# A change to a kernel

A Trainium2 kernel in raw Bass. Each change is traced through the code before it is run; then its result is given, and at the end why.

## The inputs

From the reference program:

~~~python
D_MODEL = 1024
BATCH = 1
SEQ = 512
DEPTH = 2
CHUNK = 64
N_MIXERS = 2
N_RWKV = (DEPTH + 1) // 2
N_MLSTM = DEPTH // 2
EPS = 1e-6
NEG = -1e30
RW_HEAD = 64
RW_HEADS = D_MODEL // RW_HEAD
LORA_W = 64
LORA_A = 64
LORA_G = 160
RW_SEGS = (D_MODEL, LORA_W, D_MODEL, D_MODEL, LORA_A, LORA_G)
RW_IN = sum(RW_SEGS)
GN_EPS = 64e-5
ML_HEADS = 8
ML_QK = D_MODEL // 2 // ML_HEADS
ML_V = D_MODEL // ML_HEADS
ML_QKW = 2 * ML_HEADS * ML_QK
ML_VW = ML_HEADS * ML_V
ML_IN = ML_QKW + 2 * ML_VW + 2 * ML_HEADS
CONV_W = 4
GATE_CAP = 15.0
D_FF = -(-(8 * D_MODEL) // (3 * 256)) * 256
N_RET_LAYERS = (DEPTH + 1) // 2
N_MLA_LAYERS = DEPTH // 2
ROPE_BASE = 10000.0
NORM_EPS = 1e-6
RET_HEADS = 4
RET_QK_DIM = D_MODEL // RET_HEADS
RET_V_DIM = 2 * RET_QK_DIM
RET_WIDTH = RET_HEADS * RET_V_DIM
RET_CHUNK = 128
MLA_HEADS = 16
MLA_NOPE = 128
MLA_ROPE = 64
MLA_V = 128
Q_LORA = 3 * D_MODEL // 4
KV_LORA = D_MODEL // 4
MLA_WIDTH = MLA_HEADS * MLA_V
Q_BLOCK = 128
PLE_DIM = 256
def setup_inputs(seed=0):
    out = dict(first_inputs(seed))
    for name, value in second_inputs(seed + 1).items():
        if name != "x":
            out[name + "_2"] = value
    return out
def setup_inputs(seed=0):
    import zlib
    import numpy as np
    out = dict(_drawn_inputs(seed))
    spreads = {}
    factors = {'rw_w2': 8.0,
     'rw_a0': 7.294,
     'rw_k_k': 6.302,
     'rw_k_a': 4.843,
     'rw_gn_w': 5.672,
     'rw_gn_b': 7.45,
     'ml_conv_b': 8.0,
     'ml_b_i': 23.401,
     'ml_hn_w': 4.421,
     'post_norm_g_2': 2.753,
     'ret_gn_g_2': 3.352,
     'mla_q_norm_g_2': 5.86,
     'mla_kv_norm_g_2': 3.603}
    for name, (base, spread) in spreads.items():
        noise = np.random.default_rng([zlib.crc32(name.encode()), seed]).standard_normal(out[name].shape)
        drawn = base * np.exp(spread * noise) if base else spread * noise
        out[name] = __import__('jax').numpy.asarray(drawn.astype(out[name].dtype))
    for name, factor in factors.items():
        out[name] = (out[name] * factor).astype(out[name].dtype)
    return out
~~~

## The kernel

This version passes the check below. Parts that the changes do not touch are left out, as marked.

~~~python
from contextlib import ExitStack
import numpy as np
import concourse.bass as bass
from concourse import mybir
F32 = mybir.dt.float32
F32R = mybir.dt.float32r
I32 = mybir.dt.int32
ALU = mybir.AluOpType
ACT = mybir.ActivationFunctionType
AX_X = mybir.AxisListType.X
P = 128
T = 512
D = 1024
KD = D // P
FF = 2816
KF = FF // P
EPS = 1e-6
GN_EPS = 64e-5
SLOT = 2048
SLOTS = 4
SBUF = 229344
LORA, LORA_G = 64, 160
HEAD = 64
ML_HEADS, ML_QK, ML_V, CONV_W, GATE_CAP = 8, 64, 128, 4, 15.0
RET_HEADS, RET_QK, RET_V = 4, 256, 512
MLA_HEADS, NOPE, ROPE, Q_LORA, KV_LORA, PLE = 16, 128, 64, 768, 256, 256
# ... lines 27 to 31 left out
    return out, at_
VEC, VEC_COLS = columns([
    ("ada_b", 96), ("mix", 6 * KD), ("w0", KD), ("a0", KD), ("k_k", KD), ("k_a", KD), ("r_k", KD),
# ... lines 35 to 41 stand in the diff
        self.sem, self.n = sem, 0
    def take(self, k):
        base = self.n
        self.n += k
        return base
# ... lines 47 to 60 left out
class Chip:
    def __init__(self, nc, ctx, io):
        self.nc, self.ctx, self.io = nc, ctx, io
        self.tallies = {}
        self.top = (nc.sbuf_base + 31) // 32 * 32
# ... lines 66 to 70 left out
        self.x_offset = self.top
# ... lines 72 to 74 left out
        self.ring = self.keep("ring", [P, SLOTS, SLOT])
        self.ring_low = self.over("ring_low", [P, SLOTS, SLOT], F32R, ring_offset)
        self.ones = self.keep("ones", [P, P])
        self.ident = self.keep("ident", [P, P])
# ... lines 79 to 85 left out
        self.gn_eps = self.keep("gn_eps", [P, 1])
        self.bank = [ctx.enter_context(nc.psum_tensor(f"bank{n}", [P, 512], F32)) for n in range(8)]
        self.w_full = [self.sem(f"w_full{s}") for s in range(SLOTS)]
# ... lines 89 to 93 left out
        self.w_high = self.over("w_high", [P, 2, SLOT], F32R, self.limit)
# ... lines 95 to 98 left out
    def k(self, name):
        a, b = CONST[name]
        return self.const[:, a:b]
# ... lines 102 to 108 left out
        self.top = self.floor
# ... lines 110 to 117 left out
    def keep(self, name, shape, dt=F32):
        size = 1
        for n in shape[1:]:
            size *= n
        self.names += 1
        t = self.nc.alloc_sbuf_tensor_at(f"{name}_{self.names}", shape, dt, offset=self.top)
        self.top += (size * 4 + 31) // 32 * 32
        assert self.top <= self.limit, (name, self.top)
        return t
    def over(self, name, shape, dt, offset):
        self.names += 1
        return self.nc.alloc_sbuf_tensor_at(f"{name}_{self.names}", shape, dt, offset=offset)
    def keep_pair(self, name, shape):
        offset = self.top
# ... lines 132 to 144 left out
    def keep_warm(self, pe, n):
        for _ in range(n):
            pe.matmul(self.bank[7][:, 0:P], self.ident[:, :], self.ones[:, :], start=True, stop=True)
    def slot(self, b, kt):
        return self.ring[:, b % SLOTS, 0:(SLOT // kt) * kt].rearrange("p (k n) -> p k n", k=kt)
    def wait_block(self, pe, b, i=0):
        pe.wait_ge(self.w_full[b % SLOTS], 16 * (b // SLOTS + 1) + 16 * i)
# ... lines 152 to 157 left out
    def pe_features(self, pe, b0, u0, n, kt, rhs, before=None, split=None):
        cols = 2 * P
        def split_body(i, s):
            split.wait(pe, b0 + s, i)
            self.wait_pair(pe, u0 + s, i)
            parts = split.parts(b0 + s, kt, cols)
# ... lines 164 to 184 left out
    def pe_first(self, pe, b, u, kt, rhs, before, split):
        split.wait(pe, b)
        self.wait_pair(pe, u)
        parts = split.parts(b, kt, 2 * P)
# ... lines 189 to 195 left out
    def pe_tokens(self, pe, b0, u0, n, kt, lhs, before=None, split=None):
        cols = 2 * P
# ... lines 198 to 228 left out
    def pe_long(self, pe, b0, u0, tiles, halves, kt, rhs, before=None, split=None):
        per = 2 * halves
# ... lines 231 to 260 left out
    (w_high, w_low), (x_high, x_low) = parts, moving
# ... lines 262 to 264 left out
class Split:
    def __init__(self, chip, b0, n, offset=None):
        self.c, self.b0, self.prefetched, self.swapped = chip, b0, False, False
        self.high_buf = chip.w_high if offset is None else chip.over("w_high", [P, 2, SLOT], F32R, offset)
        self.rounded, self.rest = (Step(chip, name, n, chip.tally(f"{name}{chip.phase % 2}"))
                                   for name in ("w_rounded", "w_rest"))
    def high(self, act, b, i=0, cols=SLOT, behind=None):
        self.c.wait_block(act, b, i)
        if behind is not None:
            act.wait_ge(self.c.gemm_done, 2 * (behind + 1))
        elif b - self.b0 >= 2 or self.prefetched or not isinstance(i, int):
            act.wait_ge(self.c.gemm_done, 2 * (b - 1) + 8 * i)
        act.activation(self.high_buf[:, b % 2, 0:cols], self.c.ring[:, b % SLOTS, 0:cols], ACT.Copy)\
           .then_inc(self.rounded.sem, 1)
    def place(self, b):
        n = b - self.b0
        return 1 - n if self.swapped and n < 2 else n
    def low(self, pool, b, i=0, cols=SLOT):
        pool.wait_ge(self.rounded.sem, self.rounded.of(self.place(b)) + 4 * i)
        pool.tensor_tensor(self.c.ring_low[:, b % SLOTS, 0:cols], self.c.ring[:, b % SLOTS, 0:cols],
                           self.high_buf[:, b % 2, 0:cols].bitcast(F32), ALU.subtract).then_inc(self.rest.sem, 1)
    def wait(self, pe, b, i=0):
        pe.wait_ge(self.rest.sem, self.rest.of(self.place(b)) + 4 * i)
    def parts(self, b, kt, cols):
        return [a[:, 0:kt * cols].rearrange("p (k n) -> p k n", k=kt)
                for a in (self.high_buf[:, b % 2, :], self.c.ring_low[:, b % SLOTS, :])]
class Norm:
    def __init__(self, chip, src, dst, tiles, gain, shift=None, bank=4, rstd=None, squares=None,
                 high=None, low=None, rooted=False):
        self.rooted = rooted
        self.high, self.low = high, low
        self.sq = squares or dst
        self.c, self.src, self.dst, self.tiles = chip, src, dst, tiles
        self.gain, self.shift, self.bank = gain, shift, chip.bank[bank]
# ... lines 299 to 345 left out
        sem = self.scaled[0] if self.shift or self.high else self.normed[0]
        def rest(k):
            dve.wait_ge(self.rounded[0], self.rounded[1] + k + 1)
            high = self.high(k).bitcast(F32)
            if self.shift:
                dve.scalar_tensor_tensor(out=self.low(k), in0=self.dst(k), scalar=self.shift(k), in1=high,
                                         op0=ALU.add, op1=ALU.subtract).then_inc(self.normed[0], 1)
            else:
                dve.tensor_tensor(self.low(k), self.dst(k), high, ALU.subtract).then_inc(self.normed[0], 1)
# ... lines 355 to 364 left out
    def wait(self, eng, k):
        eng.wait_ge(self.normed[0], self.normed[1] + k + 1)
class Step:
    def __init__(self, chip, name, results, tally=None):
        tally = tally or chip.step_tally()
        self.name, self.sem, self.base = name, tally.sem, tally.take(results)
    def of(self, k):
        return self.base + k + 1
# ... lines 373 to 375 left out
        self.sem = tally.sem
# ... lines 377 to 379 left out
        self.split, self.b0, self.norm = split, b0, norm
        split.prefetched = True
        chip.entries[chip.phase] = self
# ... lines 383 to 385 left out
        self.sq = chip.over("tail_squares", [P, 2, T], F32, offset)
        self.acc = chip.over("tail_sum", [P, T], F32, offset + 8 * T)
        self.cols = chip.over("tail_cols", [P, T // P], F32, offset + 12 * T)
        self.rstd = chip.bank[5]
        self.squared, self.added = Step(chip, "tail_squared", KD), Step(chip, "tail_added", KD - 2)
        self.mean, self.root, self.inverse, self.spread = (Step(chip, "tail_" + n, 1)
                                                           for n in ("mean", "root", "inverse", "spread"))
        chip.tail = self
# ... lines 394 to 447 left out
class RawEntry:
    def __init__(self, chip, split, b0, gain, high, low):
        self.split, self.b0, self.gain, self.high, self.low = split, b0, gain, high, low
        self.rounded, self.rest = (Step(chip, name, KD, chip.tally(f"{name}{chip.phase % 2}"))
                                   for name in ("entry_rounded", "entry_rest"))
        split.prefetched = True
        chip.entries[chip.phase] = self
    def parts(self, k):
        return self.high(k), self.low(k)
    def wait(self, pe, k):
        pe.wait_ge(self.rest.sem, self.rest.of(k))
class RawTail:
# ... lines 460 to 463 left out
        self.sq = chip.over("tail_squares", [P, n, 2, T], F32, offset + 4 * n * T)
        self.squared, self.added = Step(chip, "tail_squared", n * KD), Step(chip, "tail_added", n * (KD - 2))
        self.mean = Step(chip, "tail_mean", n)
        chip.tail = self
    def next(self):
        return self.c.entries[self.phase + 1]
    def tile_scalar(self, act, n):
        nxt, S = self.next(), len(self.scales)
        self.ready(act, n)
        act.activation(nxt.high(n), self.c.x[:, n, :], ACT.Copy, scale=nxt.gain(n)).then_inc(nxt.rounded.sem, 1)
        for i, scale in enumerate(self.scales):
            if n >= 3:
                act.wait_ge(self.added.sem, self.added.of(S * (n - 3) + i))
            act.activation(self.sq[:, i, n % 2, :] if n else self.acc[:, i, :], self.c.x[:, n, :], ACT.Square,
                           scale=scale(n)).then_inc(self.squared.sem, 1)
    def tile_vector(self, dve, n):
        nxt, S = self.next(), len(self.scales)
        dve.wait_ge(nxt.rounded.sem, nxt.rounded.of(n))
        dve.scalar_tensor_tensor(out=nxt.low(n), in0=self.c.x[:, n, :], scalar=nxt.gain(n),
                                 in1=nxt.high(n).bitcast(F32), op0=ALU.mult, op1=ALU.subtract)\
           .then_inc(nxt.rest.sem, 1)
# ... lines 485 to 492 left out
        S = len(self.scales)
# ... lines 494 to 523 left out
CHUNK = 64
NC_ = T // CHUNK
SEGS = ("r", "k", "v", "w", "a", "g")
MIX_ROW = {"r": 0, "w": 1, "k": 2, "v": 3, "a": 4, "g": 5}
class Rwkv:
    def __init__(self, chip):
        size = 4 * KD * T
        self.r_offset, self.k_offset, self.v_offset = chip.top, chip.top + size, chip.top + 2 * size
# ... lines 532 to 534 left out
        self.r, self.k, self.v, self.cum, self.nkk, self.kb = (self.all[:, n, :, :] for n in range(6))
        self.bsum = chip.keep("rw_bsum", [P, T])
        self.sgl = chip.keep("rw_sgl", [P, 2, T])
# ... lines 538 to 546 stand in the diff
    for h in range(2):
        mm = pe.matmul(out[h * HEAD:(h + 1) * HEAD, :], chip.ident[g, col + h:col + h + 1].to_broadcast([32, HEAD]),
                       rows[g, :], start=True, stop=True)
    return mm
def rwkv_project(chip):
    chip.limit = SBUF
# ... lines 553 to 578 left out
    b_wa, b_g, b_l, b_v = (chip.take_blocks(n) for n in (1, 1, 1, 4))
    u_r, u_k, u_wa, u_g, u_l, u_v = (chip.take_groups(n) for n in (4, 4, 1, 1, KD, 4))
    split = Split(chip, b_r, 6, offset=f.cum_offset)
# ... lines 582 to 586 left out
    squared, mean, root, inverse = (Step(chip, "rw_norm", n) for n in (KD, 1, 1, 1))
    unit, shift_mm, shift = Step(chip, "rw_unit", KD), Step(chip, "rw_shift_mm", 4), Step(chip, "rw_shift", 4)
    summed, scale, normed = Step(chip, "rw_summed", 8), Step(chip, "rw_scale", 4), Step(chip, "rw_normed", KD)
    part, mixed = Step(chip, "rw_part", 6 * KD), Step(chip, "rw_mixed", 6 * KD)
    x_rounded, x_rest = Step(chip, "rw_mix_rounded", 3 * KD), Step(chip, "rw_mix_rest", 3 * KD)
    first_done, low = Step(chip, "rw_first_done", 4), Step(chip, "rw_low", 2)
# ... lines 593 to 596 left out
    cum, bsum, bcopy = Step(chip, "rw_cumsum", KD), Step(chip, "rw_bsum", 2), Step(chip, "rw_bsum_copied", 1)
# ... lines 598 to 604 left out
    def tensor(pe):
# ... lines 606 to 630 left out
        parts = [[a[:, n, :].rearrange("p (k n) -> p k n", k=KD) for a in (w_first_high, w_first_low)]
# ... lines 632 to 706 left out
    def scalar(act):
# ... lines 708 to 801 left out
        for n in range(KD):
# ... lines 803 to 808 left out
            act.activation(sigma(n), chip.pair(u)[0][:, :], ACT.Sigmoid,
                           bias=chip.v("w0")[:, n:n + 1]).then_inc(chip.pair_free[u % 2], 1)
            act.activation(f.kb[:, n, :], chip.pair(u)[1][:, :], ACT.Sigmoid,
                           bias=chip.v("a0")[:, n:n + 1]).then_inc(chip.pair_free[u % 2], 1)
# ... lines 813 to 820 left out
    def vector(dve):
# ... lines 822 to 846 left out
        def rest(s, k):
            dve.wait_ge(x_rounded.sem, x_rounded.of(rounds[s] * KD + k))
            dve.tensor_tensor(xs_low[s][:, k, :], raw[s][:, k, :], xs_high[s][:, k, :].bitcast(F32), ALU.subtract)\
               .then_inc(x_rest.sem, 1)
# ... lines 851 to 894 left out
        for n in range(KD):
            evicted(dve, u_l + n, 0)
            dve.tensor_tensor_scan(f.cum[:, n, :], chip.k("chunk_keep"), sigma(n), 0.0, ALU.mult, ALU.add)\
               .then_inc(cum.sem, 1)
# ... lines 899 to 914 left out
    def gpsimd(pool):
        for n in range(2):
            pool.wait_ge(first_rounded.sem, first_rounded.of(n))
            pool.tensor_tensor(w_first_low[:, n, :], w_first[:, n, :], w_first_high[:, n, :].bitcast(F32),
                               ALU.subtract).then_inc(first_rest.sem, 1)
# ... lines 920 to 939 left out
class PerPair:
    def __init__(self, chip, name, per, pairs=KD):
        self.per = per
        self.step = Step(chip, "ch_" + name, per * pairs)
        self.sem = self.step.sem
    def wait(self, eng, p, k=None):
        eng.wait_ge(self.sem, self.step.of(p * self.per + (self.per - 1 if k is None else k)))
def rwkv_chunks(chip):
    f = chip.rwkv
    nc = chip.nc
    NS = 2 * (NC_ // 2)
    half_pairs = KD // 2
    low_top = chip.top
    chip.top = chip.x_offset
    SC = [chip.keep("scores_0", [P, 2, NC_, 3 * CHUNK])]
    bk = chip.keep("keys", [P, NC_, 2 * CHUNK])
    assert chip.top <= chip.x_offset + KD * T * 4
    chip.top = low_top
    SC.append(chip.keep("scores_1", [P, 2, NC_, 3 * CHUNK]))
# ... lines 959 to 975 stand in the diff
        return PerPair(chip, name, n, pairs)
    cleared = Step(chip, "ch_cleared", 3)
    grown, kept, keyed = per("grown", 2), per("kept", 1), per("keyed", 4)
    s_mm, masked = per("s_mm", 4), per("masked", 4)
    bk_mm, bk_out = per("bk_mm", 2), per("bk_out", 2)
    av_mm, a_out, v_out = per("av_mm", 2), per("a_out", 1), per("v_out", 3)
    r_mm, r_out = per("r_mm", 2), per("r_out", 2)
    level = per("level", 4)
# ... lines 984 to 988 left out
    x1_mm, x1_out, y1_mm, y1_out = per("x1_mm", 2), per("x1_out", 2), per("y1_mm", 2), per("y1_out", 2)
    y2_mm, y2_out = per("y2_mm", 2), per("y2_out", 2)
    wu_mm, u_out, w_out = per("wu_mm", 4), per("u_out", 4), per("w_out", 4)
    no_mm, n_out, o_out = per("no_mm", 2), per("n_out", 1), per("o_out", 1)
    gr_mm, g_out, r_add = per("gr_mm", 2), per("g_out", 2), per("r_add", 2)
# ... lines 994 to 1001 stand in the diff
    g1_in, g1_sum = per("g1_in", 16, 2), per("g1_sum", 1, 4)
    ada_in, ada_sum = per("ada_in", 16), per("ada_sum", 2)
    ada_biased, ada_one_plus = Step(chip, "ada_biased", 1), Step(chip, "ada_one_plus", 1)
    def rows(h):
        return slice(64 * h, 64 * h + 64)
    def bank(n, w):
        return chip.bank[n][:, :].rearrange("p (q w) -> p q w", w=w)
    def systems(buf, p):
        return buf[:, p, :].rearrange("p (s n) -> p s n", n=CHUNK)
    def chunk(c):
        return slice(c * CHUNK, (c + 1) * CHUNK)
# ... lines 1013 to 1016 left out
    def tensor(pe):
# ... lines 1018 to 1039 left out
                    mm.then_inc(bk_mm.sem, 1)
        def rows_and_values(p):
            for n in range(4):
# ... lines 1043 to 1052 stand in the diff
            first, second = 4 + 2 * part, 5 + 2 * part
            for n in range(4):
                for par in range(2):
# ... lines 1056 to 1061 left out
        def first_product(q):
            X = XY[q % 2]
            inv_in.wait(pe, q)
            level.wait(pe, q, 1)
# ... lines 1066 to 1071 left out
        def results(q):
# ... lines 1073 to 1076 left out
            if q == KD - 1:
                gated.wait(pe, 1)
# ... lines 1079 to 1082 left out
            if q >= KD - 2:
                gated.wait(pe, 2 * (q - KD + 2))
# ... lines 1085 to 1109 left out
        for p in range(-1, KD + 2):
# ... lines 1111 to 1156 left out
            if B:
                x1_out.wait(pe, q)
                level.wait(pe, q, 3)
# ... lines 1160 to 1188 left out
        for c in range(1, NC_):
            S = (X1, Y1)[(c - 1) % 2]
            for g in range(2):
                u = 2 * c + g
                state.wait(pe, u - 2)
                if c < NC_ - 1:
                    for n in range(half_pairs):
                        for h in range(2):
                            p = half_pairs * g + n
# ... lines 1198 to 1204 stand in the diff
                        p = half_pairs * g + n
                        mm = pe.matmul(bank(2 + g, CHUNK)[rows(h), n, :], S[rows(h), p, :],
                                       f.r[rows(h), p, chunk(c)], start=True, stop=True)
                mm.then_inc(os_mm.sem, 1)
            if c <= 4:
# ... lines 1210 to 1215 stand in the diff
        def grow(p):
            cum = systems(f.cum, p)
# ... lines 1218 to 1220 left out
            act.activation(e[:, :, 1:CHUNK + 1], cum, ACT.Exp, scale=-KAPPA).then_inc(grown.sem, 1)
            act.activation(en[:, :, :], cum, ACT.Exp, scale=KAPPA).then_inc(grown.sem, 1)
            grown.wait(act, p, 0)
            act.activation(ends[:, p, :], e[:, :, CHUNK], ACT.Copy).then_inc(kept.sem, 1)
# ... lines 1225 to 1233 left out
        for p in range(-1, KD + 2):
# ... lines 1235 to 1245 left out
            if C:
# ... lines 1247 to 1260 left out
                act.activation(systems(f.nkk, o), bank(1, CHUNK), ACT.Copy).then_inc(o_out.sem, 1)
# ... lines 1262 to 1269 left out
            if A:
# ... lines 1271 to 1286 left out
                act.activation(V[0:64, 1:NC_:2, :, :], v_[0:64, :, :, :], ACT.Copy).then_inc(v_out.sem, 1)
                act.activation(V[64:P, 2:NC_:2, :, :], v_[64:P, 0:3, :, :], ACT.Copy).then_inc(v_out.sem, 1)
# ... lines 1289 to 1294 left out
            if A:
                for par in range(2):
                    r_mm.wait(act, n, par)
                    act.activation(systems(f.k, n)[rows(par), :, :], bank(1 - par, CHUNK)[rows(par), :, :], ACT.Copy)\
# ... lines 1299 to 1313 stand in the diff
        dve.memset(e[:, :, 0:1], 1.0).then_inc(cleared.sem, 1)
        dve.wait_ge(cleared.sem, cleared.of(2))
# ... lines 1316 to 1391 left out
        def gated_tile(n, first):
            gate_out.wait(dve, n)
            biased.wait(dve, n)
            dve.tensor_tensor(f.v[:, n, :], chip.bank[first + 1][:, :], f.v[:, n, :], ALU.mult).then_inc(gated.sem, 1)
# ... lines 1396 to 1440 left out
                g1_row(3)
        def decay_of(g, c):
# ... lines 1443 to 1448 stand in the diff
        wu_mm.wait(dve, KD - 1)
        for g in range(2):
            dve.tensor_tensor(part(X1, g), f.k[:, half_pairs * g:half_pairs * (g + 1), chunk(0)], decay_of(g, 0),
                              ALU.mult).then_inc(state.sem, 1)
        for c in range(1, NC_ - 1):
            new = (X1, Y1)[c % 2]
            for g in range(2):
                u = 2 * c + g
                base.wait(dve, u - 2)
# ... lines 1458 to 1461 left out
                if c > 1:
                    os_mm.wait(dve, u - 4)
                dve.tensor_tensor(part(new, g), part(Tm, g), decay_of(g, c), ALU.mult).then_inc(state.sem, 1)
# ... lines 1465 to 1474 stand in the diff
            if p >= 2:
                t1_mm.wait(pool, p - 2)
            for n, dst in enumerate((Lm[p % 2], systems(f.kb, p))):
                for par in range(2):
                    pool.tensor_tensor(dst[rows(par), :, :], scores_of(p, par)[:, :, 2 * CHUNK:3 * CHUNK],
                                       chip.k("levels")[rows(par), n * CHUNK:(n + 1) * CHUNK].unsqueeze(1)
                                       .to_broadcast([64, NS, CHUNK]), ALU.mult).then_inc(level.sem, 1)
                    level.wait(pool, p, 2 * n + par)
        o_out.wait(pool, KD - 1)
        r_add.wait(pool, KD - 1)
        for g in range(2):
# ... lines 1486 to 1503 stand in the diff
        r = f.r[:, half_pairs * g:half_pairs * (g + 1), chunk(c)]
        pool.tensor_tensor(r, r, f.nkk[:, half_pairs * g:half_pairs * (g + 1), chunk(c)], ALU.add)\
            .then_inc(summed.sem, 1)
# ... lines 1507 to 1560 left out
        g1_sum.wait(sp, 3)
    diagonal = Step(chip, "ch_diagonal", 1)
    return tensor, scalar, vector, gpsimd, sync
# ... lines 1564 to 1607 stand in the diff
                mm = three(pe, chip.pair(u_o + m // 2)[m % 2][:, :], parts[m // 2], k, slice(m % 2 * P, (m % 2 + 1) * P),
# ... lines 1609 to 1637 stand in the diff
        for n in range(4, KD - 1):
# ... lines 1639 to 1679 stand in the diff
        dve.wait_ge(g1_sum.sem, g1_sum.of(KD // 2 - 1))
        ada_finish(chip, dve, 2 * KD, 3 * KD, ada_biased, ada_one_plus)
        dve.wait_ge(ada_biased.sem, ada_biased.of(0))
        dve.wait_ge(x_back.sem, x_back.landed)
        residual(chip, dve, b_o, u_o, lambda n: chip.mod[:, 16 + n:17 + n], tail)
    chip.floor = chip.base_floor
# ... lines 1686 to 1696 left out
def ffn(chip, layer):
# ... lines 1698 to 1714 left out
    split = Split(chip, b0, KF + 2 * KD)
# ... lines 1716 to 1732 left out
    gated, product = Step(chip, "ffn_gated", KF), Step(chip, "ffn_product", KF)
    rounded, rest = Step(chip, "ffn_rounded", KF), Step(chip, "ffn_rest", KF)
    def tensor(pe):
        chip.pe_first(pe, b0, u0, KD, lambda k: (h_high[:, k, :], h_low[:, k, :]), lambda k: norm.wait(pe, k), split)
        chip.pe_features(pe, b0 + 1, u0 + 1, KF - 1, KD, lambda k: (h_high[:, k, :], h_low[:, k, :]), split=split)
        chip.pe_long(pe, b1, u1, KD, 2, KF // 2, lambda k: (hid_high[:, k, :], hid_low[:, k, :]), split=split,
                     before=lambda k: pe.wait_ge(rest.sem, rest.of(k)))
        tail.tensor(pe)
    def scalar(act):
        def gate(i, s):
            chip.wait_tile(act, b0 + s, 0, i)
            act.activation(silu[:, (u0 + s) % 2, :], chip.pair(u0 + s)[0][:, :], ACT.Silu)\
               .then_inc(gated.sem, 1)
            act.wait_ge(product.sem, product.of(s) + 4 * i)
            act.activation(at(hid_high, 4 * i + s), one(prod[:, s % 2, :]), ACT.Copy).then_inc(rounded.sem, 1)
            split.high(act, b0 + s + 2, i)
# ... lines 1749 to 1817 left out
def mlstm(chip):
# ... lines 1819 to 1821 left out
    W = ML_V + 1
# ... lines 1823 to 1828 left out
    z_low = chip.over("z_low", [P, KD, T], F32R, og_offset)
    m_offset = chip.top
    m_all = chip.keep("m_all", [P, H, T])
    z_high = chip.over("z_high", [P, KD, T], F32R, m_offset)
# ... lines 1833 to 1839 left out
    cols = chip.keep("token_cols", [P, 7, ST, 1])
    rows = chip.keep("gate_rows", [40, 5, T])
# ... lines 1842 to 1850 left out
    b_g, u_g = chip.take_blocks(1), chip.take_groups(1)
    b_v, u_v = chip.take_blocks(4), chip.take_groups(4)
    b_o, u_o = chip.take_blocks(4), chip.take_groups(4)
    b_w, u_w = chip.take_blocks(4), chip.take_groups(4)
    split = Split(chip, b_qk, 17)
# ... lines 1856 to 1858 left out
    gate, gate_v = Step(chip, "ml_gate", 5), Step(chip, "ml_gate_v", 5)
# ... lines 1860 to 1864 left out
    sq, den, power, factor = Step(chip, "ml_sq", ST * H), Step(chip, "ml_den", 5 * H), Step(chip, "ml_pow", 2 * H), \
# ... lines 1866 to 1868 left out
    z_mul, z_rounded, z_ready = Step(chip, "ml_z_product", H), Step(chip, "ml_z_rounded", H), Step(chip, "ml_z", H)
# ... lines 1870 to 1882 left out
        def parts(k):
            return h_high[:, k, :], h_low[:, k, :]
# ... lines 1885 to 2036 left out
        act.activation(lf, lf, ACT.Exp, scale=-GATE_CAP).then_inc(gate.sem, 1)
        act.wait_ge(gate.sem, gate.of(3))
        act.activation(lf, lf, ACT.Ln, bias=chip.ones[32:32 + H, 0:1]).then_inc(gate.sem, 1)
# ... lines 2040 to 2151 left out
        ms, dn, rd, q, root, fac = (cols[:, n, :, :] for n in range(6))
# ... lines 2153 to 2254 left out
    def __init__(self, chip, column, tables_first=False):
        self.chip, self.column = chip, column
# ... lines 2257 to 2294 left out
    def wait(self, eng):
        eng.wait_ge(self.ready.sem, self.ready.of(0))
class Post:
    def __init__(self, chip, y, split, b0, u0):
        self.y, self.split, self.b0, self.u0 = y, split, b0, u0
        chip.post, self.chip, self.phase = self, chip, chip.phase
    def next(self):
        return self.chip.entries[self.phase + 1]
def retention(chip):
    ST, RH = T // P, RET_HEADS
    VT = RET_V // P
# ... lines 2306 to 2309 left out
    z_high = chip.over("z_high", [P, 2 * KD, T], F32R, h_offset)
    z_offset = chip.top
    z = chip.keep("z", [P, 2 * KD, T])
    z_low = chip.over("z_low", [P, 2 * KD, T], F32R, z_offset)
# ... lines 2314 to 2325 left out
    sq = chip.over("o_squared", [P, VT, T], F32, turn_offset)
# ... lines 2327 to 2329 left out
    before = chip.tail
    b_g, u_g = chip.take_blocks(8), chip.take_groups(8)
    heads = [(chip.take_blocks(4), chip.take_groups(4)) for _ in range(RH)]
    b_o, u_o = chip.take_blocks(8), chip.take_groups(4)
    split = Split(chip, b_g, b_o + 8 - b_g)
    entry = RawEntry(chip, split, b_g, lambda n: chip.fold[:, n:n + 1], lambda n: h_high[:, n, :],
                     lambda n: h_low[:, n, :])
    both, roots, inverse = Step(chip, "ret_both", 1), Step(chip, "ret_in_root", 2), Step(chip, "ret_inverse", 2)
    gated, normed, trig = Step(chip, "ret_gated", 16), Step(chip, "ret_normed", KD), Step(chip, "ret_trig", 2)
# ... lines 2339 to 2347 left out
    o_mm, sq_done, ms_mm = Step(chip, "ret_o", RH * VT), Step(chip, "ret_sq", RH * VT), Step(chip, "ret_ms", RH)
# ... lines 2349 to 2753 left out
        def low(k):
            dve.wait_ge(self.rounded.sem, self.rounded.of(k))
            dve.tensor_tensor(self.x_low[:, k, :], x[:, k, :], self.x_high[:, k, :].bitcast(F32), ALU.subtract)\
               .then_inc(self.rest.sem, 1)
# ... lines 2758 to 2767 left out
    def wait(self, pe, k):
        pe.wait_ge(self.rest.sem, self.rest.of(k))
# ... lines 2770 to 2787 left out
        def parts(k):
            return x_high[:, k, :], x_low[:, k, :]
# ... lines 2790 to 2823 left out
def mla(chip):
    ST, H = T // P, MLA_HEADS
    SCALE = float(NOPE + ROPE) ** -0.5
    QT, CT = Q_LORA // P, KV_LORA // P
# ... lines 2828 to 3011 left out
        def gate(n):
            if n % 2:
                split.high(act, b_g + n // 2 + 2, cols=SLOT if n < H - 4 else QT * 2 * P)
            act.wait_ge(gated.sem, gated.of(n))
            act.activation(z[:, n, :], z[:, n, :], ACT.Silu).then_inc(silu.sem, 1)
# ... lines 3017 to 3113 left out
        def gate(n):
            u = u_g + n // 2
            chip.wait_tile(dve, b_g + n // 2, n % 2)
            dve.tensor_tensor(z[:, n, :], chip.pair(u)[n % 2][:, :], rho[:, :], ALU.mult).then_inc(gated.sem, 1)
            dve.wait_ge(gated.sem, gated.of(n))
            dve.sem_inc(chip.pair_free[u % 2], 1)
# ... lines 3120 to 3141 left out
            def rest(n):
                g = u + 1 + n // 2
                dve.wait_ge(raised.sem, raised.of(12 * qt + n))
                if n < 4:
                    dve.scalar_tensor_tensor(out=qn_low[:, n, :], in0=chip.pair(g)[n % 2][:, :], scalar=SCALE,
                                             in1=qn_high[:, n, :].bitcast(F32), op0=ALU.mult, op1=ALU.subtract)\
                       .then_inc(raised_rest.sem, 1)
                else:
                    dve.tensor_tensor(kn_low[:, n - 4, :], chip.pair(g)[n % 2][:, :],
                                      kn_high[:, n - 4, :].bitcast(F32), ALU.subtract).then_inc(raised_rest.sem, 1)
                dve.wait_ge(raised_rest.sem, raised_rest.of(8 * qt + n))
                dve.sem_inc(chip.pair_free[g % 2], 1)
# ... lines 3154 to 3227 left out
def block_trunk(nc, io, phases):
    with ExitStack() as ctx:
# ... lines 3230 to 3286 left out
        def _(pool):
            pool.memset(chip.ident[:, :], 0.0).then_inc(const_ready, 1)
            pool.wait_ge(const_ready, CONSTS - 1)
            pool.affine_select(out=chip.ident[:, :], in_=chip.ident[:, :], compare_op=ALU.not_equal, fill=1.0,
                               base=0, pattern=[[-1, P]], channel_multiplier=1).then_inc(const_ready, 1)
# ... lines 3292 to 3347 left out
def stream_mla(i):
# ... lines 3349 to 3356 left out
    for n in range(0, MLA_HEADS, 4):
        halves = [uq[:, n:n + 4, NOPE + 32 * a:NOPE + 32 * a + 32].reshape(Q_LORA, P) for a in range(2)]
# ... lines 3359 to 3368 left out
def vectors(i):
    conv = tiles(i["ml_conv_w"][0])
    gate = np.zeros((P, 2), np.float32)
    gate[:ML_HEADS, 0], gate[32:32 + ML_HEADS, 1] = i["ml_b_i"][0], i["ml_b_f"][0]
    parts = {
# ... lines 3374 to 3383 left out
def constants():
    out = np.zeros((P, CONST_COLS), np.float32)
    p, q = np.arange(P)[:, None], np.arange(P)[None, :]
# ... lines 3387 to 3393 stand in the diff
        "levels": np.concatenate([(s // (2 * m) == u // (2 * m)) & (s // m % 2 == 0) & (u // m % 2 == 1)
                                  for m in (16, 32)], 1),
        "later": np.where(q > p, np.float32(-1e30), np.float32(0)), "inv_freq": INV_FREQ}
# ... lines 3397 to 3399 left out
_E = np.float32(10000.0)
INV_FREQ = np.stack([_E ** (-np.arange(128, dtype=np.float32) / np.float32(128)),
                     np.tile(_E ** (-np.arange(32, dtype=np.float32) / np.float32(32)), 4)], 1).astype(np.float32)
# ... lines 3403 to 3444 left out
~~~

## The check

Each version is built for the chip and then run in the instruction-level simulator with its race detector on. The run must end, and the outputs must be finite and agree with the reference within bounds. A version can fail by a data race, a semaphore race, a deadlock, NaN or inf, wrong values, a read of memory that it has not written, or a refusal by the build. The simulator fills memory that was never written with NaN and refuses most reads of bytes that still belong to an earlier tile.

## Change 1, to the kernel above

~~~diff
--- before.py
+++ after.py
@@ -35,7 +35,7 @@
     ("gn_w", KD), ("gn_b", KD), ("conv_w", CONV_W * KD), ("conv_b", KD), ("hn_w", KD), ("gate_b", 2),
     ("final_w", KD), ("c", KD), ("pre_g", 2 * KD), ("post_g", 2 * KD), ("ret_gn", 16), ("q_g", 6), ("kv_g", 2)])
 CONST, CONST_COLS = columns([
-    ("block_ones", P), ("head_groups", 64), ("chunk_keep", T), ("causal", P), ("levels", P), ("later", P),
+    ("centring", P), ("head_groups", 64), ("chunk_keep", T), ("causal", P), ("levels", P), ("later", P),
     ("inv_freq", 2)])
 class Tally:
     def __init__(self, sem):
@@ -538,9 +538,9 @@
         chip.floor = chip.top
 def head_group(n):
     return slice(32 * (n % 4), 32 * (n % 4) + 32)
-def sum_heads(chip, pe, out, n, products):
+def sum_heads(chip, pe, out, n, products, cols=slice(0, T)):
     a = n // 4
-    return pe.matmul(out[head_group(n), :], chip.k("head_groups")[:, 32 * a:32 * a + 32], products,
+    return pe.matmul(out[head_group(n), cols], chip.k("head_groups")[:, 32 * a:32 * a + 32], products,
                      start=(a == 0), stop=(a == 1))
 def spread_heads(chip, pe, out, n, rows):
     g, col = head_group(n), 32 * (n % 4) + 2 * (n // 4)
@@ -959,17 +959,20 @@
     UV = [chip.keep(f"u_v_{n}", [P, NC_, 2, CHUNK]) for n in range(2)]
     ada_slot = chip.over("ada_slot", [P, SLOT], F32, chip.ring_offset)
     spare = chip.ring_offset + 4 * SLOT
+    W = chip.keep("w_rows", [P, NS, CHUNK])
+    X1, Y1, Tm = (chip.keep(n, [P, NS, CHUNK]) for n in ("inv", "inv_t", "step_t"))
+    ends = chip.keep("chunk_decay", [P, KD, NC_])
+    assert chip.top <= SBUF - 8 * SLOT
     SC.append(chip.over("scores_2", [P, 2, NC_, 3 * CHUNK], F32, spare))
     UV.append(chip.over("u_v_2", [P, NC_, 2, CHUNK], F32, spare + 24 * NC_ * CHUNK))
-    W = chip.keep("w_rows", [P, NS, CHUNK])
     e, en = chip.keep("decay", [P, NC_, CHUNK + 1]), chip.keep("growth", [P, NC_, CHUNK])
     XY = [chip.keep("inverse_16", [P, 2, NS, CHUNK]),
           chip.over("inverse_16", [P, 2, NS, CHUNK], F32, spare + 32 * NC_ * CHUNK)]
-    X1, Y1, Tm, Lm0 = (chip.keep(n, [P, NS, CHUNK]) for n in ("inv", "inv_t", "step_t", "level"))
+    Lm0 = chip.keep("level", [P, NS, CHUNK])
     Lm = [Lm0, chip.over("level", [P, NS, CHUNK], F32, spare + 40 * NC_ * CHUNK)]
     low_t, sub = chip.keep("block_rows", [64, 272]), chip.keep("block_inverse", [64, 2, 272])
     prod_, half = chip.keep("block_product", [64, 512]), chip.keep("block_half", [64, 8, 8])
-    ends = chip.keep("chunk_decay", [P, KD, NC_])
+    f.sq = chip.over("sq", [P, KD, T], F32, chip.x_offset)
     lt_dram = nc.dram_tensor("scratch_rows", (2, 8, CHUNK + 1, CHUNK), F32, kind="Internal").ap()
     xy_dram = nc.dram_tensor("scratch_inverse", (2, 2, 8, CHUNK + 1, CHUNK), F32, kind="Internal").ap()
     def per(name, n, pairs=KD):
@@ -994,8 +997,11 @@
     US = 2 * (NC_ - 1)
     gs_mm, os_mm = per("state_mm", 1, US - 2), per("state_out_mm", 1, US)
     base, grew, state = per("state_base", 1, US - 2), per("state_grew", 1, US - 2), per("state", 1, US)
-    os_out, summed = per("state_out", 1, US), per("state_summed", 1, US + 2)
+    os_out, summed, late = per("state_out", 1, US - 4), per("state_summed", 1, US - 2), per("state_late", 1, 4)
+    f.sq_done = per("state_square", 1, NC_ - 1)
     b_g = chip.take_blocks(1)
+    b_o = b_g + 1
+    f.o_rounded, f.o_rest = Step(chip, "rw_o_rounded", 2), Step(chip, "rw_o_rest", 8)
     gate_mm, spread_mm, bonus = per("gate_mm", 1), per("bonus_spread", 1), per("bonus", 1)
     gate_out, biased, gated = per("gate_out", 1), per("bonus_biased", 1), per("bonus_gated", 1)
     g1_slot = chip.over("g1_weights", [P, 2, D], F32, chip.ring_offset)
@@ -1043,10 +1049,10 @@
                 mm = pe.transpose(chip.bank[4][:, n * P:(n + 1) * P], f.nkk[:, p, n * P:(n + 1) * P], chip.ident[:, :])
             mm.then_inc(av_mm.sem, 1)
             for n in range(3):
-                pe.transpose(chip.bank[5][:, n * P:(n + 1) * P], f.v[:, p, CHUNK + n * P:CHUNK + (n + 1) * P],
-                             chip.ident[:, :])
-            pe.matmul(chip.bank[5][0:64, 3 * P:], f.v[:, p, chunk(7)], chip.ident[:, :], start=True, stop=True)
-            pe.matmul(chip.bank[5][64:P, 3 * P:], f.v[:, p, chunk(0)], chip.ident[:, :], start=True, stop=True)\
+                pe.matmul(chip.bank[5][:, n * P:(n + 1) * P], f.v[:, p, CHUNK + n * P:CHUNK + (n + 1) * P],
+                          chip.k("centring"), start=True, stop=True)
+            pe.matmul(chip.bank[5][0:64, 3 * P:], f.v[:, p, chunk(7)], chip.k("centring"), start=True, stop=True)
+            pe.matmul(chip.bank[5][64:P, 3 * P:], f.v[:, p, chunk(0)], chip.k("centring"), start=True, stop=True)\
               .then_inc(av_mm.sem, 1)
         def outer(p, part):
             h = part
@@ -1198,7 +1204,9 @@
                             mm = pe.matmul(bank(g, CHUNK)[rows(h), n, :], f.kb[rows(h), p, chunk(c)],
                                            S[rows(h), p, :], start=True, stop=True)
                     mm.then_inc(gs_mm.sem, 1)
-                if c > 1:
+                if c == NC_ - 1:
+                    late.wait(pe, g)
+                elif c > 1:
                     os_out.wait(pe, u - 4)
                 for n in range(half_pairs):
                     for h in range(2):
@@ -1210,6 +1218,11 @@
                 if c > 1:
                     gated.wait(pe, c + 1)
                 gate_tile(3 + c, 4 + 2 * (c % 2))
+            if c in (5, 6):
+                gated.wait(pe, 6)
+                f.sq_done.wait(pe, 3)
+                for n in range(3 * (c - 5), 3 * (c - 4)):
+                    sum_heads(chip, pe, chip.bank[6], n, f.sq[:, n, 0:T // 2], slice(0, T // 2))
         pe.sem_inc(chip.gemm_done, 2)
     def scalar(act):
         act.wait_ge(cleared.sem, cleared.of(2))
@@ -1299,15 +1312,28 @@
                        .then_inc(r_out.sem, 1)
             if p == KD:
                 gate_tile(2, 0)
+        def o_high(s):
+            chip.wait_block(act, b_o + s)
+            act.activation(chip.w_high[:, (b_o + s) % 2, :], chip.ring[:, (b_o + s) % SLOTS, :], ACT.Copy)\
+               .then_inc(f.o_rounded.sem, 1)
+        o_high(0)
         gate_tile(3, 4)
         for c in range(1, NC_):
             for g in range(2):
                 u = 2 * c + g
-                os_mm.wait(act, u - 2)
-                act.activation(f.r[:, half_pairs * g:half_pairs * (g + 1), chunk(c)],
-                               bank(2 + g, CHUNK)[:, 0:half_pairs, :], ACT.Copy).then_inc(os_out.sem, 1)
+                if c < NC_ - 2:
+                    os_mm.wait(act, u - 2)
+                    act.activation(f.r[:, half_pairs * g:half_pairs * (g + 1), chunk(c)],
+                                   bank(2 + g, CHUNK)[:, 0:half_pairs, :], ACT.Copy).then_inc(os_out.sem, 1)
+            if c < NC_ - 1:
+                summed.wait(act, 2 * c - 1)
+            else:
+                late.wait(act, 1)
+            act.activation(f.sq[:, :, chunk(c - 1)], f.r[:, :, chunk(c - 1)], ACT.Square).then_inc(f.sq_done.sem, 1)
             if c <= 4:
                 gate_tile(3 + c, 4 + 2 * (c % 2))
+            if c == 1:
+                o_high(1)
     def vector(dve):
         dve.memset(XY[0][:, :, :, :], 0.0).then_inc(cleared.sem, 1)
         dve.memset(sub[:, :, :], 0.0).then_inc(cleared.sem, 1)
@@ -1443,6 +1469,19 @@
             return ends[:, half_pairs * g:half_pairs * (g + 1), c:c + 1].to_broadcast([P, half_pairs, CHUNK])
         def part(buf, g):
             return buf[:, half_pairs * g:half_pairs * (g + 1), :]
+        def o_low(n):
+            s, part_ = (b_o + n // 4) % SLOTS, slice(n % 4 * 512, (n % 4 + 1) * 512)
+            dve.wait_ge(f.o_rounded.sem, f.o_rounded.of(n // 4))
+            dve.tensor_tensor(chip.ring_low[:, s, part_], chip.ring[:, s, part_],
+                              chip.w_high[:, (b_o + n // 4) % 2, part_].bitcast(F32), ALU.subtract)\
+               .then_inc(f.o_rest.sem, 1)
+        def collect_late(c):
+            for g in range(2):
+                os_mm.wait(dve, 2 * c + g - 2)
+                dve.tensor_tensor(f.r[:, half_pairs * g:half_pairs * (g + 1), chunk(c)],
+                                  bank(2 + g, CHUNK)[:, 0:half_pairs, :],
+                                  f.nkk[:, half_pairs * g:half_pairs * (g + 1), chunk(c)], ALU.add)\
+                   .then_inc(late.sem, 1)
         bonus_tile(3, 4)
         kept.wait(dve, KD - 1)
         n_out.wait(dve, KD - 1)
@@ -1465,10 +1504,14 @@
             if c == 1:
                 gated_tile(3, 4)
             if c <= 4:
+                o_low(2 * c - 2)
                 bonus_tile(3 + c, 4 + 2 * (c % 2))
+                o_low(2 * c - 1)
                 gated_tile(3 + c, 4 + 2 * (c % 2))
+        collect_late(NC_ - 2)
         ada_sum.wait(dve, KD - 1)
         ada_finish(chip, dve, 3 * KD, 5 * KD, ada_biased, ada_one_plus)
+        collect_late(NC_ - 1)
     def gpsimd(pool):
         for p in range(KD):
             masked.wait(pool, p)
@@ -1486,18 +1529,15 @@
             pool.tensor_copy(f.r[:, half_pairs * g:half_pairs * (g + 1), chunk(0)],
                              f.nkk[:, half_pairs * g:half_pairs * (g + 1), chunk(0)]).then_inc(summed.sem, 1)
         y2_mm.wait(pool, KD - 1)
-        for c in range(1, NC_):
+        for c in range(1, NC_ - 1):
             for g in range(2):
                 u = 2 * c + g
                 here = slice(half_pairs * g, half_pairs * (g + 1))
-                if c < NC_ - 1:
-                    state.wait(pool, u - 2)
-                    pool.tensor_tensor(Tm[:, here, :], (X1, Y1)[(c - 1) % 2][:, here, :], f.k[:, here, chunk(c)],
-                                       ALU.add).then_inc(base.sem, 1)
+                state.wait(pool, u - 2)
+                pool.tensor_tensor(Tm[:, here, :], (X1, Y1)[(c - 1) % 2][:, here, :], f.k[:, here, chunk(c)],
+                                   ALU.add).then_inc(base.sem, 1)
                 if c > 1:
                     collect(pool, u - 2)
-        for g in range(2):
-            collect(pool, 2 * (NC_ - 1) + g)
     def collect(pool, u):
         c, g = u // 2, u % 2
         os_out.wait(pool, u - 2)
@@ -1564,44 +1604,47 @@
 def rwkv_output(chip):
     chip.limit = SBUF - 8 * SLOT
     f = chip.rwkv
-    sq = chip.keep("sq", [P, 4, T])
     rows = chip.keep("gn_rows", [P, T])
     b_o, u_o = chip.take_blocks(4), chip.take_groups(4)
     z, scaled = f.k, f.v
     z_high = chip.over("z_high", [P, KD, T], F32R, f.nkk_offset)
     z_low = chip.over("z_low", [P, KD, T], F32R, f.v_offset)
-    split, split_last = Split(chip, b_o, 2), Split(chip, b_o + 2, 2, offset=f.r_offset)
+    split_last = Split(chip, b_o + 2, 2, offset=f.r_offset)
     tail = Tail(chip, f.kb_offset, u_o)
     x_back, g1_in = Load(chip), Load(chip)
     g1 = chip.keep("g1_weights", [P, KD // 2, D])
     g1_sum = Step(chip, "rw_g1_sum", KD // 2)
     ada_biased, ada_one_plus = Step(chip, "ada_biased", 1), Step(chip, "ada_one_plus", 0)
-    mean_mm, centred, sq_done = Step(chip, "rw_mean", KD), Step(chip, "rw_centred", KD), Step(chip, "rw_sq", KD)
-    var_mm, root, inverse = Step(chip, "rw_var", KD), Step(chip, "rw_root", 1), Step(chip, "rw_inverse", 1)
-    with_gate_dve, with_gate_pool = Step(chip, "rw_with_gate_dve", 4), Step(chip, "rw_with_gate_pool", 4)
+    sq_done, var_mm = Step(chip, "rw_sq", 1), Step(chip, "rw_var", 2)
+    root, inverse = Step(chip, "rw_root", 2), Step(chip, "rw_inverse", 2)
+    with_gate = Step(chip, "rw_with_gate", KD)
     spread, unit, gated = Step(chip, "rw_spread", KD), Step(chip, "rw_unit", KD), Step(chip, "rw_gated", KD)
     z_rounded, z_rest = Step(chip, "rw_z_rounded", KD), Step(chip, "rw_z_rest", KD)
     spread_bank = (4, 5, 7, 6)
+    halves = (slice(0, T // 2), slice(T // 2, T))
     def tensor(pe):
-        for n in range(KD + 2):
-            if n < KD:
-                if n >= 2:
-                    pe.wait_ge(centred.sem, centred.of(n - 2))
-                pe.matmul(chip.bank[4 + n % 2][:, :], chip.k("block_ones"), f.r[:, n, :], start=True, stop=True)\
-                  .then_inc(mean_mm.sem, 1)
-            if n >= 2:
-                pe.wait_ge(sq_done.sem, sq_done.of(n - 2))
-                sum_heads(chip, pe, chip.bank[6], n - 2, sq[:, (n - 2) % 4, :]).then_inc(var_mm.sem, 1)
-        pe.wait_ge(centred.sem, centred.of(KD - 1))
-        pe.wait_ge(inverse.sem, inverse.of(0))
+        for n in range(6, KD):
+            mm = sum_heads(chip, pe, chip.bank[6], n, f.sq[:, n, 0:T // 2], slice(0, T // 2))
+        mm.then_inc(var_mm.sem, 1)
         for n in range(KD):
+            sum_heads(chip, pe, chip.bank[6], n, f.sq[:, n, T // 2:T - CHUNK], slice(T // 2, T - CHUNK))
+        pe.wait_ge(sq_done.sem, sq_done.of(0))
+        for n in range(KD):
+            mm = sum_heads(chip, pe, chip.bank[6], n, f.sq[:, n, T - CHUNK:T], slice(T - CHUNK, T))
+        mm.then_inc(var_mm.sem, 1)
+        chip.keep_warm(pe, 12)
+        def spread_tile(n):
             if n >= 4:
                 pe.wait_ge(unit.sem, unit.of(n - 4))
             spread_heads(chip, pe, chip.bank[spread_bank[n % 4]][:, :], n, rows).then_inc(spread.sem, 1)
+        pe.wait_ge(inverse.sem, inverse.of(1))
+        for n in range(4):
+            spread_tile(n)
         for s in range(2):
-            split.wait(pe, b_o + s)
+            pe.wait_ge(f.o_rest.sem, f.o_rest.of(4 * s + 3))
             chip.wait_pair(pe, u_o + s)
-        parts = [split.parts(b_o + s, KD, 2 * P) for s in range(2)]
+        parts = [[a[:, :].rearrange("p (k n) -> p k n", k=KD)
+                  for a in (chip.w_high[:, (b_o + s) % 2, :], chip.ring_low[:, (b_o + s) % SLOTS, :])] for s in range(2)]
         for k in range(KD):
             pe.wait_ge(z_rest.sem, z_rest.of(k))
             for m in range(4):
@@ -1609,29 +1652,25 @@
                            (z_high[:, k, :], z_low[:, k, :]), k == 0, k == KD - 1)
                 if k == KD - 1:
                     mm.then_inc(chip.gemm_done, 1)
+            if k + 4 < KD:
+                spread_tile(k + 4)
         chip.pe_features(pe, b_o + 2, u_o + 2, 2, KD, lambda k: (z_high[:, k, :], z_low[:, k, :]), split=split_last)
         tail.tensor(pe)
     def scalar(act):
+        last = slice(T - CHUNK, T)
+        act.activation(f.sq[:, :, last], f.r[:, :, last], ACT.Square).then_inc(sq_done.sem, 1)
         act.dma_start(g1[:, :, :], chip.io["gains"][0, 0, 1]).then_inc(g1_in.sem, 16)
+        for n, cols in enumerate(halves):
+            act.wait_ge(var_mm.sem, var_mm.of(n))
+            act.activation(rows[:, cols], chip.bank[6][:, cols], ACT.Sqrt, bias=chip.gn_eps[:, :], scale=1.0 / HEAD)\
+               .then_inc(root.sem, 1)
         act.dma_start(chip.x[:, :, :], chip.io["x"].rearrange("(k p) t -> p k t", p=P)).then_inc(x_back.sem, 16)
-        split.high(act, b_o)
-        for n in range(KD):
-            act.wait_ge(centred.sem, centred.of(n))
-            if n >= 4:
-                act.wait_ge(var_mm.sem, var_mm.of(n - 4))
-            act.activation(sq[:, n % 4, :], f.r[:, n, :], ACT.Square).then_inc(sq_done.sem, 1)
-        act.wait_ge(var_mm.sem, var_mm.of(KD - 1))
-        act.activation(rows[:, :], chip.bank[6][:, :], ACT.Sqrt, bias=chip.gn_eps[:, :], scale=1.0 / HEAD)\
-           .then_inc(root.sem, 1)
-        split.high(act, b_o + 1)
         for n in range(KD):
             act.wait_ge(gated.sem, gated.of(n))
             act.activation(z_high[:, n, :], z[:, n, :], ACT.Copy).then_inc(z_rounded.sem, 1)
-            if n == 3:
-                act.wait_ge(with_gate_dve.sem, with_gate_dve.of(3))
-                act.wait_ge(with_gate_pool.sem, with_gate_pool.of(3))
-                split_last.high(act, b_o + 2)
-        split_last.high(act, b_o + 3)
+            if n in (4, 5):
+                act.wait_ge(with_gate.sem, with_gate.of(KD - 1))
+                split_last.high(act, b_o + n - 2)
         for n in range(4):
             tail.square(act, n)
         tail.next().split.high(act, tail.next().b0)
@@ -1639,41 +1678,31 @@
             tail.square(act, n)
         tail.scalar(act)
     def gpsimd(pool):
-        split.low(pool, b_o)
-        for n in range(4, KD):
-            pool.wait_ge(sq_done.sem, sq_done.of(n))
-            pool.tensor_tensor(z[:, n, :], f.r[:, n, :], f.cum[:, n, :], ALU.mult).then_inc(with_gate_pool.sem, 1)
-        split.low(pool, b_o + 1)
-        for n in range(KD):
-            pool.wait_ge(z_rounded.sem, z_rounded.of(n))
-            pool.tensor_tensor(z_low[:, n, :], z[:, n, :], z_high[:, n, :].bitcast(F32), ALU.subtract)\
-                .then_inc(z_rest.sem, 1)
-        split_last.low(pool, b_o + 2)
-        split_last.low(pool, b_o + 3)
         tail.gpsimd(pool)
     def vector(dve):
-        def with_gate(n):
-            dve.tensor_tensor(z[:, n, :], f.r[:, n, :], f.cum[:, n, :], ALU.mult).then_inc(with_gate_dve.sem, 1)
-        for n in range(KD):
-            dve.wait_ge(mean_mm.sem, mean_mm.of(n))
-            dve.scalar_tensor_tensor(out=f.r[:, n, :], in0=chip.bank[4 + n % 2][:, :], scalar=-1.0 / HEAD,
-                                     in1=f.r[:, n, :], op0=ALU.mult, op1=ALU.add).then_inc(centred.sem, 1)
-        dve.wait_ge(centred.sem, centred.of(2))
-        for n in range(3):
-            with_gate(n)
-        dve.wait_ge(root.sem, root.of(0))
-        dve.reciprocal(rows[:, :], rows[:, :]).then_inc(inverse.sem, 1)
-        with_gate(3)
+        def gate(n):
+            dve.tensor_tensor(z[:, n, :], f.r[:, n, :], f.cum[:, n, :], ALU.mult).then_inc(with_gate.sem, 1)
+        for n in range(4):
+            gate(n)
+        for n, cols in enumerate(halves):
+            dve.wait_ge(root.sem, root.of(n))
+            dve.reciprocal(rows[:, cols], rows[:, cols]).then_inc(inverse.sem, 1)
+        def rest(n):
+            dve.wait_ge(z_rounded.sem, z_rounded.of(n))
+            dve.tensor_tensor(z_low[:, n, :], z[:, n, :], z_high[:, n, :].bitcast(F32), ALU.subtract)\
+               .then_inc(z_rest.sem, 1)
         for n in range(KD):
             dve.wait_ge(spread.sem, spread.of(n))
-            if n < 4:
-                dve.wait_ge(with_gate_dve.sem, with_gate_dve.of(n))
-            else:
-                dve.wait_ge(with_gate_pool.sem, with_gate_pool.of(n - 4))
+            dve.wait_ge(with_gate.sem, with_gate.of(n))
             dve.tensor_tensor(z[:, n, :], chip.bank[spread_bank[n % 4]][:, :], z[:, n, :], ALU.mult)\
                .then_inc(unit.sem, 1)
             dve.wait_ge(unit.sem, unit.of(n))
             dve.tensor_tensor(z[:, n, :], z[:, n, :], scaled[:, n, :], ALU.add).then_inc(gated.sem, 1)
+            if n < 4:
+                gate(4 + n)
+            rest(n)
+        split_last.low(dve, b_o + 2)
+        split_last.low(dve, b_o + 3)
         dve.wait_ge(g1_in.sem, g1_in.landed)
         for n in range(KD // 2):
             ada_tile(chip, dve, g1[:, n, :], 2 * KD + KD // 2 + n).then_inc(g1_sum.sem, 1)
@@ -3387,7 +3416,7 @@
     s, t, same = p % 64, q % 64, p // 64 == q // 64
     u = t[:, :64]
     made = {
-        "block_ones": same,
+        "centring": (p == q) - same / np.float32(HEAD),
         "head_groups": np.concatenate([np.arange(32)[None, :] == 2 * n + p // 64 for n in range(2)], 1),
         "chunk_keep": np.broadcast_to(np.arange(T) % CHUNK != 0, (P, T)),
         "causal": np.concatenate([s <= u, s < u], 1),
~~~

### Trace

1. Hunks in order.
- `block_ones` becomes `centring`, same width; value `(p == q) - same / HEAD`.
- `sum_heads` gains `cols`; `start=(a == 0), stop=(a == 1)` with `a = n // 4` stays.
- Allocation: `W`, `X1`, `Y1`, `Tm`, `ends` move ahead of `e`, `en`, `XY`, `Lm0`, with an assert; `f.sq` lies over `x_offset`.
- Steps, US = 14: `os_out` 10, `summed` 12, `late` 4, `f.sq_done` 7, `o_rounded` 2, `o_rest` 8; `b_o = b_g + 1`.
- `rows_and_values`: bank 5 transposes become matmuls against `centring`.
- PE state loop: `late.wait` at c = 7; `sum_heads` into bank 6, columns 0:256, at c = 5, 6.
- ACT: `o_high` writes `w_high`; copies only for c < 6; squares into `f.sq`.
- DVE: `o_low` writes `ring_low`; `collect_late` reads banks 2, 3 and writes `f.r`.
- Pool: loop ends at c = 6; final collects removed.
- `rwkv_output`: mean and centring removed; variance in bank 6 in column pieces; root and reciprocal in halves; spreads 4..7 inside the k loop; `rest` and `split_last.low` on DVE.

2. Centring. A matmul with `f.v` slice as stationary and `centring` as moving gives v transposed times (I − same/64), each token's values less the head mean. The head output is linear in v, so it arrives centred. Operands are fp32 SBUF, output fp32 PSUM, each with `start=True, stop=True`. `f.v` itself is not changed, so the bonus term keeps raw v.

3. Space. `w_high` was laid at `self.limit`, and `rwkv_output` sets the limit to `SBUF - 8 * SLOT` = 229344 − 16384 = 212960, the size of [P, 2, 2048] fp32. Buffers kept after the assert (`e`, `en`, `XY[0]`, `Lm0`, `low_t`, `sub`, `prod_`, `half`) may fall under `w_high`; those used in the state loop sit below it. Total size is unchanged. The starting top is left out, so the assert cannot be summed. `o_high(0)` follows the pair loop on ACT; the waits tying it to the last users of those buffers are in lines left out.

4. `f.sq` over `SC[0]` and `bk`. First write at c = 1 after `summed.wait(act, 1)`. The pool's chunk 0 copies follow `o_out.wait(pool, KD - 1)` and `r_add.wait(pool, KD - 1)`, the end of the last pair, which places the score readers earlier.

5. State loop counts. ACT copies for c = 1..5: ten increments, index u − 2 = 0..9. PE waits `os_out` index u − 4 for c = 2..6: 0..9, in range. At c = 7 it waits `late` index g, met by `collect_late(6)`, which waits `os_mm` 10, 11 (c = 6). `collect_late(7)` waits 12, 13. Pool collects u − 2 for c = 2..6, chunks 1..5, waiting `os_out` 0..9; with two chunk 0 copies `summed` reaches 12. ACT at c waits `summed` index 2c − 1: c = 1 gives 1 (chunk 0, both halves), c = 6 gives 11 (chunk 5). At c = 7 `late` index 1 covers chunk 6. Seven squares, seven `sq_done`. No cycle: `collect_late(6)` needs only PE at c = 6.

6. `o_high` and `o_low`. `o_low(n)` for c = 1..4 runs n = 0..7; n = 4 at c = 3 needs `o_rounded` 1, issued by ACT after c = 1, behind `gate_tile(4)`, which needs nothing from DVE's c = 3. `o_low` reads `ring` and writes `ring_low` at the same columns, as `Split.low` does. `w_high` index `(b_o + n // 4) % 2` matches `o_high`. The loads of blocks `b_o`, `b_o + 1` into a ring also used by `ada_slot`, `g1_slot` and the spare buffers are in lines left out.

7. Bank 6 reuse. `gate_tile(3 + c, 4 + 2 * (c % 2))` uses banks 6, 7 for tiles 4 and 6. `gated.wait(pe, 6)` covers tile 6's `gated_tile`, which itself waited on `gate_out` and `biased`. `f.sq_done.wait(pe, 3)` covers chunks 0..3, columns 0:256. Both reads are ordered.

8. Accumulation groups in bank 6. `head_group(n)` is quadrant n % 4; n and n + 4 form one group. Columns 0:256: c = 5 starts n = 0, 1, 2; c = 6 starts n = 3 and closes n = 4, 5; the next phase closes n = 6, 7. Groups in quadrants 2 and 3 stay open across the phase end; no printed line writes bank 6 between. Then columns 256:448 start and close in all four quadrants, then 448:512. The Trainium skill, PSUM — Partial Sum Buffer, states that a starting matmul clears written-bits over its bank and quadrant but not data; each earlier group is closed by then, so the sums survive.

9. Is the first root ordered against the later matmuls in bank 6? PE:
`mm.then_inc(var_mm.sem, 1)` after n = 7 on columns 0:256, value base + 1;
then at once `sum_heads(chip, pe, chip.bank[6], n, f.sq[:, n, T // 2:T - CHUNK], slice(T // 2, T - CHUNK))` for n = 0..7;
then `pe.wait_ge(sq_done.sem, sq_done.of(0))` and eight more into 448:512.
ACT: `act.wait_ge(var_mm.sem, var_mm.of(n))` with n = 0, then `act.activation(rows[:, cols], chip.bank[6][:, cols], ACT.Sqrt, ...)` reading columns 0:256 on all 128 partitions.
That read waits only for base + 1. PE never waits on `root` before its sixteen further writes; its only wait is `sq_done`, raised by the Square ahead of the Sqrt, and its next is `inverse.of(1)`, after them. So ACT reads bank 6 in all four quadrants while PE may write bank 6 in the same quadrants. The same page states that two engines on one bank and quadrant collide even at disjoint columns, and that guards go by bank, not address. The passing code waited on `var_mm.of(KD - 1)` before its single root; the split removes that order. This is an unordered PSUM bank conflict.

10. Overwrite of `chip.x`. The `x_back` DMA writes the bytes of `f.sq`. It is issued after `act.wait_ge(var_mm.sem, var_mm.of(1))`, which marks the last reader; the tensor engine page states matmuls complete in program order. Closed by that wait.

11. Spreads. `spread_bank` 6 for n = 3 follows `inverse.of(1)`, hence both roots. `spread_tile(k + 4)` waits `unit.of(k)`, already implied by `z_rest.of(k)`. DVE at n = 4 needs spread 4, issued after k = 0, which needs only `rest(0)`; no cycle. Banks 4..7 do not touch open output groups if `pair` uses banks 0..3; that line is left out. `keep_warm` writes bank 7 before spread 2 on the same queue.

12. DVE order. `gate(4 + n)` gives `with_gate` indices 4..7 in order; each `unit` product waits its index. `rest(n)` writes `z_low` over `f.v` tile n after `z_rounded.of(n)`, which follows `gated.of(n)`, the read of `scaled`. `split_last.high` overwrites `f.r` after `with_gate.of(7)`; the Square read of `f.r` precedes `var_mm`, and so the spreads. `b - b0` is 0 or 1, so no `gemm_done` wait arises.

13. Weighing. Counts, values and waits hold in steps 2, 5, 8, 10 to 12; steps 3 and 6 rest partly on unseen lines. Step 9 shows a missing order that exists on every schedule: the ScalarE read of `chip.bank[6][:, 0:256]` against TensorE writes to columns 256:512 of the same bank and quadrants. The bytes are disjoint, so a check by address alone would let it by, but as a bank conflict it is a data race. The forecast is failure there, at the first Sqrt of `rwkv_output`.

Verdict before the run: it fails with a data race (chance of passing: 17 in 100).

### Result

The version failed with a data race.

~~~text
PsumBankConflict: PSUM bank conflict (core 0): Activation READ(bank6) and the earlier PE WRITE(bank6) both use PSUM bank 6, partitions 0-31, and nothing orders them: the earlier instruction is PE instruction #2525 and engine Activation is only synchronized with PE instructions through #2520.
Prior Instruction I-3846 :  PE Matmult out=[dt.float32@bank6_set+256:[[512, 32], [1, 192]]] in=[dt.float32@sq_59_107_set+2304:[[4096, 128], [1, 192]], dt.float32@const_9_57_set+160:[[1090, 128], [1, 32]]] start_tensor_calc=False stop_tensor_calc=True tile_size=(128, 32) tile_position=(0, 0) 
Current Instruction I-13143 : ACT Activation wait:S[step11]>=29 out=[dt.float32@gn_rows_61_109_set:[[512, 128], [1, 256]]] in=[dt.float32@bank6_set:[[512, 128], [1, 256]], dt.float32@gn_eps_13_61_set:[[1, 128], [1, 1]], 0.015625, 0] func=ActivationFunctionType.Sqrt  update:S[step12]++1
~~~

## Trying a fix

Step 9 found it: the Sqrt waits `var_mm.of(0)`, covering PE #2520; #2525 is n = 4 on columns 256:448, partitions 0-31. A PE wait on `root.of(0)` before those writes orders both quarters of the reuse and keeps the two halves; moving the Sqrt's wait would merge them.

~~~diff
--- before.py
+++ after.py
@@ -1627,4 +1627,5 @@
             mm = sum_heads(chip, pe, chip.bank[6], n, f.sq[:, n, 0:T // 2], slice(0, T // 2))
         mm.then_inc(var_mm.sem, 1)
+        pe.wait_ge(root.sem, root.of(0))
         for n in range(KD):
             sum_heads(chip, pe, chip.bank[6], n, f.sq[:, n, T // 2:T - CHUNK], slice(T // 2, T - CHUNK))
~~~

The first Sqrt now completes before any PE write to columns 256:512, and the second waits `var_mm.of(1)` behind all of them. No cycle arises: the first Sqrt needs only `var_mm.of(0)`, which PE raises before its new wait, and the final Square precedes it on ACT. No count or space changes. The remaining risk is a later hidden fault in the reordered output phase, where left-out tail and load lines meet the moved buffers. Chance of passing: 84 in 100.

The patched version passed the check.

The run confirms that a PE wait on `root.of(0)` closes the conflict; it was not run on a chip. The patch cures the fault and keeps both halves, but gives up the overlap of the first Sqrt with the later variance matmuls. "both quarters of the reuse" is false: the writes behind the wait cover columns 256:448 and 448:512, 192 and 64 of 512. The forecast's left-out tail and load lines stayed a guess.

## Why change 1 failed

The rule that decides the case comes from the Trainium skill, PSUM — Partial Sum Buffer: accesses by two engines to one bank and quadrant must be ordered, even at disjoint columns. Before the change, the single root waited on `var_mm.of(KD - 1)`, behind every variance matmul.

A chip would be harmed whenever the accesses overlap: that page reports a collision error, status 1004, and mostly wrong data for the reader. Overlap is likely, since PE goes on to its eight writes to columns 256:448 at once after the increment that this Sqrt waits for (not run).

The trace in hindsight. Step 9 decided it. The message bears out step 13 on disjoint bytes: the check goes by bank and partitions.

Step 11 is false in "needs only `rest(0)`": k = 0 also follows the waits on `inverse.of(1)`, `f.o_rest.of(3)`, `f.o_rest.of(7)` and two `chip.wait_pair` calls. The patched version keeps these lines and ran to the end.

Steps 3, 4, 6, 7 and 11 rested partly on left-out lines (starting top, ring loads, `gate_tile`, `pair`); the patched version passes the check with them unchanged. No second fault was reported.

To carry over. When a PSUM result is split by columns so that one engine can read the first part early, check which bank and quadrants the remaining matmuls write. If they share them with the read, the parts need separate banks or quadrants, or a wait that orders the read and those writes, whichever of them comes first.
